# A change to a kernel

A Trainium2 kernel in Tile. Each change is traced through the code before it is run; then its result is given, and at the end why.

## The inputs

From the reference program:

~~~python
D_MODEL = 1024
BATCH = 1
SEQ = 2048
DEPTH = 1
CHUNK = 64
EPS = 1e-6
D_MLSTM = D_MODEL // 2
D_RGLRU = D_MODEL // 2
D_SSD = D_MODEL // 2
D_MIX = D_MLSTM + D_RGLRU + D_SSD
MLSTM_HEADS = 4
MLSTM_HEAD_DIM = D_MLSTM // MLSTM_HEADS
RGLRU_BLOCKS = 8
RGLRU_BLOCK_DIM = D_RGLRU // RGLRU_BLOCKS
RGLRU_C = 8.0
SSD_HEAD_DIM = 64
SSD_HEADS = D_SSD // SSD_HEAD_DIM
SSD_GROUPS = 2
SSD_STATE = 128
SSD_CONV_CH = D_SSD + 2 * SSD_GROUPS * SSD_STATE
CONV_WIDTH = 4
FFN_CONV_WIDTH = 3
D_FF = 2816
IN_SIZES = (D_MLSTM, D_MLSTM, MLSTM_HEADS, MLSTM_HEADS, D_RGLRU, D_RGLRU, D_SSD, SSD_CONV_CH, SSD_HEADS)
D_IN = D_MLSTM * 2 + MLSTM_HEADS * 2 + D_RGLRU * 2 + D_SSD + SSD_CONV_CH + SSD_HEADS
kernel_name = "hymba_mlstm_rglru_ssd_convffn_sandwich"
_first_inputs = setup_inputs
~~~

The reference program's inputs, by name, type and shape:

~~~text
x: float32 [1, 2048, 1024]
norm_mix_pre: float32 [1, 1024]
norm_mix_post: float32 [1, 1024]
norm_ffn_pre: float32 [1, 1024]
norm_ffn_post: float32 [1, 1024]
w_in: float32 [1, 1024, 3600]
conv_m_w: float32 [1, 4, 512]
conv_m_b: float32 [1, 512]
w_q_m: float32 [1, 4, 128, 128]
w_k_m: float32 [1, 4, 128, 128]
w_v_m: float32 [1, 4, 128, 128]
b_i_m: float32 [1, 4]
b_f_m: float32 [1, 4]
norm_m: float32 [1, 512]
conv_r_w: float32 [1, 4, 512]
conv_r_b: float32 [1, 512]
w_a_r: float32 [1, 8, 64, 64]
b_a_r: float32 [1, 512]
w_x_r: float32 [1, 8, 64, 64]
b_x_r: float32 [1, 512]
lam_r: float32 [1, 512]
conv_s_w: float32 [1, 4, 1024]
conv_s_b: float32 [1, 1024]
dt_bias_s: float32 [1, 8]
a_log_s: float32 [1, 8]
d_skip_s: float32 [1, 8]
norm_s: float32 [1, 512]
w_out: float32 [1, 1536, 1024]
w_up: float32 [1, 1024, 5632]
conv_f_w: float32 [1, 3, 5632]
conv_f_b: float32 [1, 5632]
w_down: float32 [1, 2816, 1024]
~~~

## The kernel

This version passes the check below. Parts that the changes do not touch are left out, as marked.

~~~python
import math
from contextlib import ExitStack
import concourse.bass as bass
import concourse.tile as tile
from concourse import mybir
from concourse.masks import make_identity
from concourse._compat import with_exitstack
F32 = mybir.dt.float32
F32R = mybir.dt.float32r
AF = mybir.ActivationFunctionType
ALU = mybir.AluOpType
P = 128
S = 2048
D = 1024
KT = D // P
TH = 1024
NHALF = S // TH
NCH = TH // P
DFF = 2816
NFF = DFF // P
# ... lines 21 to 29 left out
PRE_D, PRE_D_AT = [(i, j) for i in range(2) for j in range(11)], 20
PRE_B, PRE_U = 11, (8, 11, 14, 17)
# ... lines 32 to 37 left out
NA, ZX, W_AT, S_AT = 2, 5, 0, 1
# ... lines 39 to 41 left out
LAST_K = (3, 2, 4, 1, 0, 5, 9, 6, 8, 7, 11, 10)
# ... lines 43 to 54 left out
NPAR = _n
@with_exitstack
def tile_hymba_layer(ctx: ExitStack, tc: tile.TileContext, io, out, scr):
# ... lines 58 to 60 left out
    def c_tile(shape, name, dt=F32):
        return const.tile(shape, dt, name=name, tag=name)
# ... lines 63 to 65 left out
    def halves(n, k):
        return [c_tile([P, k, NCH], f"{n}{half}") for half in range(NHALF)]
    gt = halves("gt", 20)
    cs = halves("cs", 4)
# ... lines 70 to 79 left out
        nc.scalar.activation(junk, src, AF.Square, accum_out=ss)
        nc.scalar.activation(ss, ss, AF.Sqrt, scale=scale, bias=epst)
        nc.vector.reciprocal(ss, ss)
    def winograd_diffs(out, b11, b12, b21, b22):
        nc.vector.tensor_tensor(out[:, 0], b12, b11, op=ALU.subtract)
        nc.gpsimd.tensor_tensor(out[:, 2], b22, b12, op=ALU.subtract)
        nc.vector.tensor_tensor(out[:, 1], b22, out[:, 0], op=ALU.subtract)
        nc.vector.tensor_tensor(out[:, 3], out[:, 1], b21, op=ALU.subtract)
    def split3(pss, lhs, rhs, first, last):
        lh, ll = lhs
        rh, rl = rhs
        a = nc.tensor.matmul(pss, lh, rh, start=first, stop=False, skip_group_check=True)
        nc.tensor.matmul(pss, lh, rl, start=False, stop=False, skip_group_check=True)
        nc.tensor.matmul(pss, ll, rh, start=False, stop=last, skip_group_check=True)
        return a
    class Product:
        def __init__(self, hp, sp, rp, pu, src, nm, banks, raws=3, cs=4, cps=4):
# ... lines 97 to 103 left out
        def bank(self, nm):
            return self.pu.tile([P, 512], F32, name=nm, tag="pu", bufs=self.banks)
        def parts(self, pool, src, nm, tag, bufs, lo_eng):
            hi = pool.tile([P, 512], F32R, name=nm + "h", tag=tag, bufs=bufs)
            self.last = nc.scalar.activation(hi, src, AF.Copy).ins
            lo = pool.tile([P, 512], F32R, name=nm + "l", tag=tag, bufs=bufs)
            lo_eng.tensor_tensor(lo, src, hi.bitcast(F32), op=ALU.subtract)
            return hi, lo
        def sub(self, nm, a, b, op=ALU.subtract):
            t = self.rp.tile([P, 512], F32, name=nm, tag="T", bufs=self.raws + 2)
            nc.vector.tensor_tensor(t, a, b, op=op)
            return t
        def whole_block(self, name, pool, nm):
            hi, lo = (
                pool.tile([P, 4, 512], F32R, name=nm + name + q, tag="H" + name, bufs=2) for q in "hl"
# ... lines 119 to 122 left out
        def block(self, half, k, name, lo_eng, pool=None, raw=None):
            n = f"{self.nm}A{half}_{k}{name}"
            i, j = int(name[1]) - 1, int(name[2]) - 1
            rp, tag, bufs = raw or (self.rp, "T", self.raws + 2)
            r = rp.tile([P, 512], F32, name=n, tag=tag, bufs=bufs)
            t0 = half * TH + i * 512
# ... lines 129 to 134 left out
            hi, lo = self.H[k][name]
            nc.scalar.activation(hi, r, AF.Copy)
            lo_eng.tensor_tensor(lo, r, hi.bitcast(F32), op=ALU.subtract)
        def sums(self, half, k):
            n = f"{self.nm}S{half}_{k}"
            t0 = half * TH
# ... lines 141 to 144 left out
            a11, a12, a21, a22 = r1[:, 0:512], r2[:, 0:512], r1[:, 512:], r2[:, 512:]
            h = self.H[k]
            s1 = self.sub(n + "s1", a21, a22, ALU.add)
            h["s1"] = self.parts(self.sp("s1"), s1, n + "s1", "Hs1", 8, nc.gpsimd)
            s2 = self.sub(n + "s2", s1, a11)
            h["s2"] = self.parts(self.sp("s2"), s2, n + "s2", "Hs2", 8, nc.gpsimd)
            s4 = self.sub(n + "s4", a12, s2)
            h["s4"] = self.parts(self.sp("s4"), s4, n + "s4", "Hs4", 8, nc.vector)
            s3 = self.sub(n + "s3", a11, a21)
            h["s3"] = self.parts(self.sp("s3"), s3, n + "s3", "Hs3", 8, nc.gpsimd)
        def presum(self, half, k, pools, with_parts):
            (rp, rt, rb), (cp, ct, cb) = pools
            n = f"{self.nm}Q{half}_{k}"
            t0 = half * TH
            r = [rp.tile([P, 2, 512], F32, name=n + q, tag=rt, bufs=rb) for q in "ab"]
            for j in range(2):
                nc.sync.dma_start(r[j].rearrange("p a b -> p (a b)"), self.src[4 * j + k, :, t0 : t0 + TH])
            a11, a21, a12, a22 = r[0][:, 0], r[0][:, 1], r[1][:, 0], r[1][:, 1]
            if with_parts:
                for name, src in (("a11", a11), ("a12", a12), ("a22", a22)):
                    eng = nc.gpsimd if k % 2 else nc.vector
                    self.H[k][name] = self.parts(self.hp, src, n + name, "H" + name, 8, eng)
            c = cp.tile([P, 512], F32, name=n + "c", tag=ct, bufs=cb)
            nc.vector.tensor_tensor(c, a11, a21, op=ALU.subtract)
            nc.vector.tensor_tensor(a21, a21, a22, op=ALU.add)
            nc.vector.tensor_tensor(a11, a21, a11, op=ALU.subtract)
            nc.vector.tensor_tensor(a12, a12, a11, op=ALU.subtract)
            def store():
                for i, q in enumerate((a21, a11, c, a12)):
                    nc.sync.dma_start(self.summed[half, i, :, k], q)
            return store
        def summed_of(self, half, name):
            i = int(name[1]) - 1
            for q in range(2):
                r = self.rp.tile([P, 2, 512], F32, name=f"{self.nm}S{half}_{q}{name}r", tag="raw", bufs=self.raws)
                self.load = nc.sync.dma_start(r, self.summed[half, i, :, 2 * q : 2 * q + 2]).ins
                for j in range(2):
                    k = 2 * q + j
                    eng = nc.vector if k % 2 else nc.gpsimd
                    self.H[k][name] = self.parts(
                        self.sp(name), r[:, j], f"{self.nm}S{half}_{k}{name}", "H" + name, 8, eng
                    )
        def all_sums(self, half):
            t0 = half * TH
            pool = self.sp("s3")
            s3 = [None] * 4
            def entry(k, name, src, eng):
                self.H[k][name] = self.parts(self.sp(name), src, f"{self.nm}S{half}_{k}{name}", "H" + name, 8, eng)
            for k in (0, 1, 3, 2):
                n = f"{self.nm}S{half}_{k}"
                if k in (0, 3):
                    r = [self.rp.tile([P, 2, 512], F32, name=n + q, tag="raw", bufs=self.raws) for q in "ab"]
                    for j in range(2):
                        dst = r[j].rearrange("p a b -> p (a b)")
                        nc.sync.dma_start(dst, self.src[4 * j + k, :, t0 : t0 + TH])
                    (a11, a21), (a12, a22) = ((q[:, 0], q[:, 1]) for q in r)
                else:
                    a = []
                    for q in range(4):
                        t = pool.tile([P, 512], F32, name=f"{n}r{q}", tag="Hs3", bufs=8)
                        o = t0 + 512 * (q % 2)
                        nc.sync.dma_start(t, self.src[4 * (q // 2) + k, :, o : o + 512])
                        a.append(t)
                    a11, a21, a12, a22 = a
                nc.vector.tensor_tensor(a22, a21, a22, op=ALU.add)
                entry(k, "s1", a22, nc.gpsimd if k % 2 else nc.vector)
                if k in (0, 3):
                    nc.vector.tensor_tensor(a21, a11, a21, op=ALU.subtract)
                    s3[k] = a21
                else:
                    s3[k] = self.sub(n + "s3", a11, a21)
                nc.vector.tensor_tensor(a11, a22, a11, op=ALU.subtract)
                entry(k, "s2", a11, nc.gpsimd if k % 2 else nc.vector)
                nc.vector.tensor_tensor(a12, a12, a11, op=ALU.subtract)
                entry(k, "s4", a12, nc.vector)
                yield
# ... lines 221 to 227 stand in the diff
            nc.sync.dma_start(rb, w_ap[:, 2:4, :])
            b11, b21, b22, b12 = ra[:, 0], ra[:, 1], rb[:, 0], rb[:, 1]
            w = {}
            def ent(n, src):
                eng = nc.vector if n in on_dve else nc.gpsimd
                if self.wp1 is not None and n in (("T1", "T2") if sums_first else ("b11", "b21")):
                    w[n] = self.parts(self.wp1, src, nm + n, "w1", 4, eng)
                else:
                    w[n] = self.parts(tp, src, nm + n, "w", self.ws, eng)
# ... lines 237 to 252 stand in the diff
                ent("b21", b21)
            return w
        def last_unit(self, tp, w, nm, after):
            ca = tp.tile([P, TH], F32, name=nm + "ca", tag="c", bufs=self.cs)
            cb = tp.tile([P, TH], F32, name=nm + "cb", tag="c", bufs=self.cs)
            def product(wn, hn):
                pss = self.bank(nm + hn)
                for k in range(4):
                    sl = slice(k * P, (k + 1) * P)
                    split3(pss, (w[wn][0][:, sl], w[wn][1][:, sl]), self.H[k][hn], k == 0, k == 3)
                return pss
            def t(n):
                return (self.kp or tp).tile([P, 512], F32, name=nm + n, tag="cp", bufs=4)
            def step(dst, a, b, op=ALU.add):
                with tc.high_priority(offset=EVAC):
                    nc.vector.tensor_tensor(dst, a, b, op=op)
                return dst
            P1 = product("b11", "a11")
            p1 = t("p1")
            with tc.high_priority(offset=EVAC):
                nc.scalar.activation(p1, P1, AF.Copy)
            P2 = product("b21", "a12")
            step(ca[:, 0:512], P2, p1)
            P6 = product("T2", "s2")
            u2 = step(p1, P6, p1)
            P7 = product("T3", "s3")
            u3 = step(t("u3"), P7, u2)
            P4 = product("T4", "a22")
            step(ca[:, 512:], u3, P4, ALU.subtract)
            after(0, ca, cb)
            P5 = product("T1", "s1")
            step(cb[:, 512:], P5, u3)
            step(u2, P5, u2)
            after(1, ca, cb)
            P3 = product("b22", "s4")
            step(cb[:, 0:512], P3, u2)
            after(2, ca, cb)
            return ca, cb
        def unit(self, tp, w, nm, after=None, sums_first=False):
            H = self.H
            def product(pss, wn, hn, first):
                for k in range(4):
                    sl = slice(k * P, (k + 1) * P)
                    split3(pss, (w[wn][0][:, sl], w[wn][1][:, sl]), H[k][hn], first and k == 0, k == 3)
                done.append(hn)
            def keep(src, n2):
                c_ = (self.kp or tp).tile([P, 512], F32, name=nm + n2, tag="cp", bufs=self.cps)
                nc.scalar.activation(c_, src, AF.Copy)
                return c_
            done = []
            def step():
                if after is not None:
                    after(done[-1])
            ca = tp.tile([P, TH], F32, name=nm + "ca", tag="c", bufs=self.cs)
            cb = tp.tile([P, TH], F32, name=nm + "cb", tag="c", bufs=self.cs)
            if sums_first:
                Z, X, W, U, Y, V = (self.bank(nm + n) for n in "ZXWUYV")
# ... lines 310 to 321 left out
                with tc.high_priority(offset=EVAC):
                    p1 = keep(Y, "p1")
                u2 = (self.kp or tp).tile([P, 512], F32, name=nm + "u2", tag="cp", bufs=self.cps)
# ... lines 325 to 338 left out
            X, Y, Z, V = (self.bank(nm + n) for n in "XYZV")
            product(X, "b11", "a11", True)
            with tc.high_priority(offset=EVAC):
                p1 = keep(X, "p1")
# ... lines 343 to 350 left out
            with tc.high_priority(offset=EVAC):
                p5 = keep(Z, "p5")
            step()
            product(X, "T2", "s2", False)
            with tc.high_priority(offset=EVAC):
                u2 = keep(X, "u2")
# ... lines 357 to 362 left out
            with tc.high_priority(offset=EVAC):
                u3 = keep(X, "u3")
# ... lines 365 to 368 left out
    def conv(tp, c_, taps, bias, tail, half, nm, bufs=4):
        n = len(taps)
        u = tp.tile([P, TH], F32, name=nm, tag="c", bufs=bufs)
        nc.scalar.activation(u, c_, AF.Identity, scale=taps[n - 1], bias=bias)
        for sh in range(1, n):
            w_ = taps[n - 1 - sh]
            nc.vector.scalar_tensor_tensor(
                u[:, sh:], c_[:, 0 : TH - sh], w_, u[:, sh:], op0=ALU.mult, op1=ALU.add
            )
            if half > 0:
                nc.vector.scalar_tensor_tensor(
                    u[:, 0:sh], tail[:, n - 1 - sh :], w_, u[:, 0:sh], op0=ALU.mult, op1=ALU.add
                )
        if half < NHALF - 1:
            nc.vector.tensor_copy(tail, c_[:, TH - (n - 1) : TH])
        return u
    late = []
    def store_late(dst, src, eng=nc.sync):
# ... lines 387 to 396 left out
            return rg.tile([P, *dims], F32, name=nm, tag="cp", bufs=cps)
# ... lines 398 to 452 left out
        nc.scalar.activation(e, ax, AF.Exp, scale=-1.0)
# ... lines 454 to 471 left out
    def load_wo(k, raw=None):
        hp, np_ = wo_pool[:2]
        par = prep_pool[2]
        pool, tag, bufs = raw or ((np_, "nraw", 1) if k < 4 else (wo_pool[2], "raw", 2))
        src = pool.tile([P, D], F32, name=f"wor{k}", tag=tag, bufs=bufs)
# ... lines 477 to 490 left out
    def phase_i():
        c1 = ExitStack()
        ip = c1.enter_context(tc.tile_pool(name="ip", bufs=1))
        hx = ExitStack()
        hp = hx.enter_context(tc.tile_pool(name="hp", bufs=1, reuse_waits="tile", side="right"))
# ... lines 496 to 498 left out
        rp = cx.enter_context(tc.tile_pool(name="rp", bufs=1))
        px_ = ExitStack()
        pu = px_.enter_context(tc.tile_pool(name="pu", bufs=1, space=PSUM))
# ... lines 502 to 511 left out
        par = ip.tile([P, NPAR], F32, name="par", tag="par")
# ... lines 513 to 518 left out
        tails = ip.tile([P, 16, 3], F32, name="tails", tag="tails")
        prod = Product(hp, lambda n: sp, rp, pu, scr["hT"], "i", 6)
        prod.whole, prod.ws = True, 18
        def norm_tile(pool, tt, xt, bufs, blocks=None):
# ... lines 523 to 540 left out
            def store():
                nc.sync.dma_start(scr["hT"][:, :, tt * P : (tt + 1) * P].rearrange("k p t -> p k t"), hT)
# ... lines 543 to 550 left out
            def bank(n):
                return ps.tile([P, 512], F32, name=f"{n}{half}", tag=ptag, bufs=2 if ptag == "px" else 1)
# ... lines 553 to 626 left out
        def t_units(half, tp, tu, between=None, tail=None, w=None):
# ... lines 628 to 681 left out
            def weights(ci):
                src = io["win_n0"] if ci == 0 else io["win_n"][ci - 1]
                ncol = src.shape[2]
                w = []
                for kh in range(2):
                    nm = f"n{half}_{ci}{kh}"
                    hi, lo = place(nm + "h", ncol), place(nm + "l", ncol)
                    early = ci == chunks[0] or chunks[0] == half == 0
                    for q in range(2 if early else 1):
                        ks = slice(2 * q, 2 * q + 2) if early else slice(0, 4)
                        if early:
                            raw = rp.tile([P, 2, ncol], F32, name=f"{nm}r{q}", tag="raw", bufs=prod.raws)
                        else:
                            raw = pools[-1].tile([P, 4, ncol], F32, name=nm + "r", tag="nraw", bufs=rbufs)
                        nc.sync.dma_start(raw, src[:, kh * 4 + ks.start : kh * 4 + ks.stop])
                        nc.scalar.activation(hi[:, ks], raw, AF.Copy)
                        (nc.vector if half == 0 or early else nc.gpsimd).tensor_tensor(
                            lo[:, ks], raw, hi[:, ks].bitcast(F32), op=ALU.subtract
                        )
                    w.append((hi, lo))
                return w, ncol
# ... lines 703 to 738 left out
        def open_pool(ctx_, nm, side="left"):
            return ctx_.enter_context(tc.tile_pool(name=nm, bufs=1, reuse_waits="tile", side=side))
# ... lines 741 to 849 left out
    def prep(tt, ps, tag, bufs=2):
        bp, ident, _ = prep_pool
        def short(nm, dt=F32):
            return bp.tile([P, 4, P], dt, name=f"{nm}{tt}", tag="cp", bufs=CPS)
# ... lines 854 to 868 left out
        nc.scalar.activation(r, r, AF.Sqrt, scale=1.0 / P, bias=epst)
# ... lines 870 to 893 left out
    def out_weights():
        wo_pool.append(wo_ctx.enter_context(tc.tile_pool(name="wp", bufs=1, reuse_waits="tile", side="right")))
# ... lines 896 to 898 left out
    def phase_m(c1, hx, rest, psum, gates):
        mp = c1.enter_context(tc.tile_pool(name="mp", bufs=1, reuse_waits="tile"))
        cp = c1.enter_context(tc.tile_pool(name="mc", bufs=1, reuse_waits="tile"))
# ... lines 902 to 910 left out
            def tile(self, shape, dt, name, tag, bufs):
                if tag == "rw":
                    return bpp.tile(shape, dt, name=name, tag="c", bufs=4)
                if tag in ("r10", "r11", "mt"):
                    return bpp.tile(shape, dt, name=name, tag="cp", bufs=CPS)
                n = math.prod(shape[1:])
                v = self.big[0 : shape[0], self.used : self.used + n]
                self.used += n
                assert self.used <= D
                return v.rearrange("p (a b) -> p a b", a=shape[1]) if len(shape) == 3 else v
        ps = c1.enter_context(tc.tile_pool(name="pm", bufs=1, space=PSUM, reuse_waits="tile"))
        psum.append(ps)
        def bank(nm, tag, bufs=1):
            return ps.tile([P, 512], F32, name=nm, tag=tag, bufs=bufs)
        def t2(nm, shape, tag, bufs):
            return mp.tile(list(shape), F32, name=nm, tag=tag, bufs=bufs)
        def keep(nm, shape):
            return cp.tile(list(shape), F32, name=nm, tag=nm)
# ... lines 929 to 935 left out
        par = keep("mpar", [P, NPAR])
# ... lines 937 to 986 left out
        def mlstm_pre(h, g, loaded, st):
# ... lines 988 to 1000 left out
            W = t2(nm + "W", [P, 2], "Wk", 3)
# ... lines 1002 to 1202 left out
        first = []
# ... lines 1204 to 1213 left out
        def add(gen, n, p0, p1, then=None):
# ... lines 1215 to 1231 left out
    first = phase_i()
    NJ = NFF // 2
    NU = 8
    dram = ctx.enter_context(tc.tile_pool(name="dram", bufs=1, space=bass.MemoryType.DRAM))
    aS = dram.tile([NU, P, NJ, 7, P], F32, name="aS", tag="aS")
    W = {}
# ... lines 1238 to 1267 left out
    def phase_b(up_prod, first):
        ctx2 = ExitStack()
        bp = ctx2.enter_context(tc.tile_pool(name="bp", bufs=1, reuse_waits="tile"))
# ... lines 1271 to 1280 left out
        def mix(tt, y):
            pm = [up_prod.bank(f"mix{tt}_{n}") for n in range(2)]
            order = [(n, k) for n in range(2) for k in range(12)]
            if tt == 0:
                order = [(n, k) for k in range(12) for n in range(2)]
            if tt == NT - 1:
                order = [(n, k) for k in LAST_K for n in range(2)]
# ... lines 1288 to 1292 left out
        def post(tt, pm):
# ... lines 1294 to 1296 left out
            s2 = uh.tile([P, 1], F32, name=f"bs{tt}b", tag="bs", bufs=4)
# ... lines 1298 to 1325 left out
            nc.sync.dma_start(scr["h2T"][:, :, ts_].rearrange("k p t -> p k t"), hT)
        nxt = first
        NT = S // P
        posts = []
        pm = store = None
        for tt in range(NT):
            cur = nxt
# ... lines 1333 to 1337 left out
            rest = mix(tt, cur)
            prev, pm = pm, next(rest)
            if tt + 1 < NT:
                nxt = next(coming)
                for _ in rest:
                    pass
            if tt >= 1:
                posts.append(post(tt - 1, prev))
                next(posts[-1])
                next(posts[-1])
            for _ in rest:
                pass
            if store is not None:
                store()
                store = None
            if PRE_B <= tt < PRE_B + 4:
                store = up_prod.presum(0, tt - PRE_B, ((bp, "uraw", 2), (bp, "us", 1)), True)
        ctx2.close()
        wo_ctx.close()
        return posts[-1], post(NT - 1, pm)
    def phase_u(prod, post_14, post_15):
        c1 = ExitStack()
        up = c1.enter_context(tc.tile_pool(name="up", bufs=1, reuse_waits="tile"))
        us = {
            n: c1.enter_context(tc.tile_pool(name="u" + n, bufs=1, reuse_waits="tile"))
            for n in ("s3", "s4", "s2", "s1")
        }
        uw = c1.enter_context(tc.tile_pool(name="uw", bufs=1, reuse_waits="tile"))
        rp = c1.enter_context(tc.tile_pool(name="urp", bufs=1, reuse_waits="tile"))
        par = up.tile([P, 176], F32, name="upar", tag="upar")
        nc.sync.dma_start(par, io["par"][:, COLS["cfw"][0] : COLS["cfw"][0] + 176])
        ftail = up.tile([P, 2 * NFF, 2], F32, name="ftail", tag="ftail")
        prod.sp, prod.rp, prod.kp = us.get, rp, up
        def next_half(n):
            if n[0] == "s":
                prod.summed_of(1, n)
# ... lines 1374 to 1380 stand in the diff
        with tc.issue_after(prod.load):
            next(post_14, None)
        for n in ("s2", "s4", "s3"):
            prod.summed_of(0, n)
        def finish_b(n):
            if n == "s1":
                next(post_15)
            elif n == "s3":
                with tc.issue_after(prod.load):
                    next(post_15, None)
        def down_head():
            uh = prod.hp
            for j in range(NHEAD):
                r, t = (rp.tile([P, 4, 256], F32, name=f"d{n}{j}", tag="raw", bufs=prod.raws) for n in "rT")
                nc.sync.dma_start(r[:, 0:3], io["wdn"][0, j, :, 0:3])
                nc.sync.dma_start(t, scr["diffs"][0, j])
                wh, wl = (
                    [
                        uh.tile([P, 2, 256], F32R, name=f"d{n}{j}_{i}", tag=("Ha11", "Ha12")[j], bufs=8)
                        for i in range(4)
                    ]
                    for n in "hl"
                )
                for i, src in enumerate((r[:, 0:2], r[:, 2:3], t[:, 0:2], t[:, 2:4])):
                    n = src.shape[1]
                    nc.scalar.activation(wh[i][:, 0:n], src, AF.Copy)
                    nc.gpsimd.tensor_tensor(
                        wl[i][:, 0:n], src, wh[i][:, 0:n].bitcast(F32), op=ALU.subtract
                    )
                W[0, j] = [[w_[i // 2 if i < 3 else (i + 1) // 2][:, i % 2 if i < 3 else (i + 1) % 2] for i in range(7)]
                           for w_ in (wh, wl)]
                for u in range(2):
                    a = rp.tile([P, 7, P], F32, name=f"da{u}_{j}", tag="raw", bufs=prod.raws)
                    nc.sync.dma_start(a, aS[u, :, j])
                    n = ("s2", "s3")[u]
                    (h0, l0), (h1, l1) = (
                        [us[n].tile([P, 4, P], F32R, name=f"d{q}{u}_{j}_{i}", tag="H" + n, bufs=8) for q in "hl"]
                        for i in range(2)
                    )
                    nc.scalar.activation(h0[:, 0:3], a[:, 0:3], AF.Copy)
                    nc.gpsimd.tensor_tensor(l0[:, 0:3], a[:, 0:3], h0[:, 0:3].bitcast(F32), op=ALU.subtract)
                    nc.scalar.activation(h1, a[:, 3:7], AF.Copy)
                    nc.vector.tensor_tensor(l1, a[:, 3:7], h1.bitcast(F32), op=ALU.subtract)
                    A[0, u, j] = blocks_of(h0, 3) + blocks_of(h1, 4), blocks_of(l0, 3) + blocks_of(l1, 4)
        kept = {}
        def store_a(half, j, us_, slots, src, eng):
            dst = aS[4 * half + us_.start : 4 * half + us_.stop, :, j, slots, :]
            eng.dma_start(dst.rearrange("u p i t -> p u (i t)"), src)
        def operand(half, b, ug, h=slice(0, 4), eng=nc.sync):
            j = b % NJ
            n = h.stop - h.start
            v = ug.rearrange("p (u i t) -> p u i t", u=4, i=2)[:, h]
            if b < NJ:
                kept[j] = ug
                store_a(half, j, h, slice(0, 1), v[:, :, 0], eng)
                return None
            w = kept[j].rearrange("p (u i t) -> p u i t", u=4, i=2)[:, h]
            store_a(half, j, h, slice(1, 3), v.rearrange("p u i t -> p u (i t)"), eng)
            a11, a21, a12, a22 = w[:, :, 0], w[:, :, 1], v[:, :, 0], v[:, :, 1]
            c = rp.tile([P, n, P], F32, name=f"us{half}_{j}_{h.start}", tag="T", bufs=prod.raws + 2)
            nc.vector.tensor_tensor(c, a11, a21, op=ALU.subtract)
            nc.vector.tensor_tensor(a21, a21, a22, op=ALU.add)
            nc.vector.tensor_tensor(a11, a21, a11, op=ALU.subtract)
            nc.vector.tensor_tensor(a12, a12, a11, op=ALU.subtract)
            def store():
                for i, q in enumerate((a21, a11, c, a12)):
                    store_a(half, j, h, slice(3 + i, 4 + i), q, eng)
            return store
        def last(cur, nm, half, b):
            u = [prod.hp.tile([P, TH], F32, name=f"{nm}v{blk}", tag="c", bufs=prod.cs) for blk in (b, NFF + b)]
            def conv_part(c_, i, h):
                blk = (b, NFF + b)[i]
                w_ = [par[:, 3 * blk + k : 3 * blk + k + 1] for k in range(3)]
                hs = slice(h * 512, (h + 1) * 512)
                nc.scalar.activation(
                    u[i][:, hs], c_[:, hs], AF.Identity, scale=w_[2], bias=par[:, 132 + blk : 133 + blk]
                )
                for sh in (1, 2):
                    end = TH if h else 512
                    nc.vector.scalar_tensor_tensor(
                        u[i][:, h * 512 + sh : end], c_[:, h * 512 : end - sh], w_[2 - sh],
                        u[i][:, h * 512 + sh : end], op0=ALU.mult, op1=ALU.add,
                    )
                    if h == 0:
                        nc.vector.scalar_tensor_tensor(
                            u[i][:, 0:sh], ftail[:, blk, 2 - sh :], w_[2 - sh], u[i][:, 0:sh],
                            op0=ALU.mult, op1=ALU.add,
                        )
                        nc.vector.scalar_tensor_tensor(
                            u[i][:, 512 : 512 + sh], c_[:, 512 - sh : 512], w_[2 - sh], u[i][:, 512 : 512 + sh],
                            op0=ALU.mult, op1=ALU.add,
                        )
            def gate(h):
                hs = slice(h * 512, (h + 1) * 512)
                nc.vector.tensor_tensor(u[0][:, hs], u[0][:, hs], u[1][:, hs], op=ALU.mult)
                operand(half, b, u[0], slice(2 * h, 2 * h + 2), nc.gpsimd)()
            def after(n, ca, cb):
                if n == 0:
                    down_head()
                    conv_part(ca, 0, 1)
                    conv_part(ca, 0, 0)
                    nc.scalar.activation(u[0], u[0], AF.Gelu_apprx_tanh)
                elif n == 1:
                    conv_part(cb, 1, 1)
                else:
                    conv_part(cb, 1, 0)
                    gate(0)
                    gate(1)
            prod.last_unit(prod.hp, cur, nm, after)
            for j in range(NHEAD):
                for u in range(2):
                    products(0, u, (j,))
        def prediffs(ps_, j):
            r, t = (
                rp.tile([P, 4, 256], F32, name=f"p{ps_}_{j}{n}", tag="raw", bufs=prod.raws) for n in "rT"
            )
            nc.sync.dma_start(r, io["wdn"][ps_, j])
# ... lines 1498 to 1540 stand in the diff
        up_prod = Product(uh, None, None, pu, scr["h2T"], "u", 8, 4, 7)
        up_prod.summed = scr["summed"]
        phase_u(up_prod, *phase_b(up_prod, first))
    def phase_d():
        ctx2 = ExitStack()
        pools = {
            tag: ctx2.enter_context(tc.tile_pool(name="d" + tag, bufs=1, reuse_waits="tile"))
            for tag in ("W2", "W1", "gf", "y", "p1", "ss", "ssd_", "a", "k4", "A", "W0")
        }
        def tile_(shape, name, tag, bufs=1, dt=F32):
            return pools[tag].tile(shape, dt, name=name, tag=tag, bufs=bufs)
        AHEAD = 3
        raw = {}
        fin = {}
        def w_tiles(nm, j):
            tag, n = ("W0", 2) if j in (2, 3) else ("W1", NJ - 4) if j < NJ - 2 else ("W2", 2)
            return [tile_([P, 7, 256], nm + p, tag, 2 * n, F32R) for p in "hl"]
        def weights(ps_, j):
            nm = f"d{ps_}_{j}"
            wr = tile_([P, 4, 256], nm + "r", "k4", 4)
            T = tile_([P, 4, 256], nm + "T", "k4", 4)
            if (ps_, j) in PRE_D:
                nc.sync.dma_start(wr[:, 0:3], io["wdn"][ps_, j, :, 0:3])
                nc.sync.dma_start(T, scr["diffs"][ps_, j])
            else:
                nc.sync.dma_start(wr, io["wdn"][ps_, j])
                winograd_diffs(T, wr[:, 0], wr[:, 3], wr[:, 1], wr[:, 2])
            wh, wl = w_tiles(nm, j)
            nc.scalar.activation(wh[:, 0:3], wr[:, 0:3], AF.Copy)
            nc.gpsimd.tensor_tensor(wl[:, 0:3], wr[:, 0:3], wh[:, 0:3].bitcast(F32), op=ALU.subtract)
            nc.scalar.activation(wh[:, 3:7], T, AF.Copy)
            nc.vector.tensor_tensor(wl[:, 3:7], T, wh[:, 3:7].bitcast(F32), op=ALU.subtract)
            W[ps_, j] = blocks_of(wh), blocks_of(wl)
        def load(ps_, u, j):
            a = tile_([P, 7, P], f"e{ps_}_{u}_{j}a", "a", 3)
            nc.sync.dma_start(a, aS[u, :, j])
            raw[ps_, u, j] = a
        def tokens(ps_, u, j):
            cn = f"e{ps_}_{u}_{j}"
            a = raw.pop((ps_, u, j))
            ah = tile_([P, 7, P], cn + "h", "A", 8, dt=F32R)
            al = tile_([P, 7, P], cn + "l", "A", 8, dt=F32R)
            nc.scalar.activation(ah, a, AF.Copy)
            nc.vector.tensor_tensor(al, a, ah.bitcast(F32), op=ALU.subtract)
            A[ps_, u, j] = blocks_of(ah), blocks_of(al)
        def prefetch(u):
            us = slice(2 * u * P, 2 * (u + 1) * P)
# ... lines 1588 to 1624 left out
        def finish(ps_, u, banks):
            un = f"e{ps_}_{u}"
            R1, R2, R6, R5, R3, R7, R4 = [banks[i // 2][:, i % 2] for i in range(7)]
            p1 = tile_([P, 256], un + "p1", "p1")
# ... lines 1629 to 1690 left out
        def prepare(i):
            if i < len(seq) and seq[i] in place:
                n = place[seq[i]]
                if n + 1 < len(todo):
                    load(*todo[n + 1])
                ps_, u, j = todo[n]
                if ps_ == 0 and u == 0:
                    weights(0, j)
                if ps_ == 0 and u == 1 and j in W_AGAIN:
                    weights(0, W_AGAIN.index(j))
                tokens(ps_, u, j)
# ... lines 1702 to 1707 left out
        for i, (ps_, u, j) in enumerate(seq):
# ... lines 1709 to 1723 left out
        for st in pending:
# ... lines 1725 to 1738 left out
    par = np.concatenate(
        [
            cols(g["norm_mix_pre"]), cols(g["norm_ffn_pre"]),
            taps(g["conv_m_w"]), cols(g["conv_m_b"]),
            taps(g["conv_r_w"]), cols(g["conv_r_b"]), cols(g["b_a_r"]), cols(g["b_x_r"]), cols(g["lam_r"]),
            taps(g["conv_s_w"]), cols(g["conv_s_b"]),
# ... lines 1745 to 1768 left out
    wup_u = pairs(g["w_up"][0].reshape(D, 2, NFF, P).transpose(0, 2, 1, 3))
    wdn = g["w_down"][0].reshape(2, NFF // 2, P, 2, 2, 256).transpose(3, 1, 2, 4, 0, 5)
    wdn = wdn.reshape(2, NFF // 2, P, 4, 256)[:, :, :, [0, 1, 3, 2], :]
# ... lines 1772 to 1792 left out
def _program(arrays):
# ... lines 1794 to 1796 left out
    io = {
        k: nc.dram_tensor(f"in_{k}_dram", a.shape, mybir.dt.from_np(a.dtype), kind="ExternalInput").ap()
        for k, a in arrays.items()
    }
    out = nc.dram_tensor("out_0_dram", (S, D), F32, kind="ExternalOutput").ap()
    with _tile.TileContext(nc) as tc:
        with tc.tile_pool(name="scr", bufs=1, space=bass.MemoryType.DRAM) as dp:
# ... lines 1804 to 1807 left out
                "gate": dp.tile([S, D], F32, name="gate", tag="gate"),
                "yn": dp.tile([S, D], F32, name="yns", tag="yns"),
                "yrT": dp.tile([4, P, S], F32, name="yrT", tag="yrT"),
                "summed": dp.tile([NHALF, 4, P, 4, 512], F32, name="summed", tag="summed"),
                "diffs": dp.tile([2, NFF // 2, P, 4, 256], F32, name="diffs", tag="diffs"),
# ... lines 1813 to 1826 left out
~~~

## The check

Each version is built for the chip and then run in the instruction-level simulator with its race detector on. The run must end, and the outputs must be finite and agree with the reference within bounds. A version can fail by a data race, a semaphore race, a deadlock, NaN or inf, wrong values, a read of memory that it has not written, or a refusal by the build. The simulator fills memory that was never written with NaN and refuses most reads of bytes that still belong to an earlier tile. Tile gives a tile its slot at its first write; tiles of one tag take their slots in the order in which the code first writes them, while other ready work may be reordered; a deadlock over slots is found when the kernel is built.

## Change 1, to the kernel above

~~~diff
--- before.py
+++ after.py
@@ -221,7 +221,7 @@
             for k in (0, 1, 3, 2):
                 entry(k, "s3", s3[k], nc.vector if k % 2 else nc.gpsimd)
             yield
-        def weights(self, tp, w_ap, nm, sums_first=False, on_dve=()):
+        def weights(self, tp, w_ap, nm, sums_first=False, on_dve=(), diffs=None, save=None):
             ra = self.rp.tile([P, 2, 512], F32, name=nm + "ra", tag="raw", bufs=self.raws)
             nc.sync.dma_start(ra, w_ap[:, 0:2, :])
             rb = self.rp.tile([P, 2, 512], F32, name=nm + "rb", tag="raw", bufs=self.raws)
@@ -237,16 +237,26 @@
             if not sums_first:
                 ent("b11", b11)
                 ent("b21", b21)
-            T1 = self.sub(nm + "T1", b12, b11)
-            T2 = self.sub(nm + "T2", b22, T1)
-            T4 = self.sub(nm + "T4", T2, b21)
+            def loaded(i):
+                t = self.rp.tile([P, 512], F32, name=f"{nm}T{i + 1}", tag="T", bufs=self.raws + 2)
+                nc.sync.dma_start(t, diffs[:, i])
+                return t
+            if diffs is not None:
+                T1, T2, T4 = (loaded(i) for i in (0, 1, 3))
+            else:
+                T1 = self.sub(nm + "T1", b12, b11)
+                T2 = self.sub(nm + "T2", b22, T1)
+                T4 = self.sub(nm + "T4", T2, b21)
             if not sums_first:
                 ent("T4", T4)
             ent("T1", T1)
             ent("T2", T2)
             ent("b22", b22)
-            T3 = self.sub(nm + "T3", b22, b12)
+            T3 = self.sub(nm + "T3", b22, b12) if diffs is None else loaded(2)
             ent("T3", T3)
+            if save is not None:
+                for i, t in enumerate((T1, T2, T3, T4)):
+                    nc.sync.dma_start(save[:, i], t)
             if sums_first:
                 ent("b11", b11)
                 ent("T4", T4)
@@ -1374,7 +1384,8 @@
             else:
                 for k in range(4):
                     prod.block(1, k, n, nc.gpsimd if k % 2 else nc.vector)
-        w = prod.weights(uw, io["wup_u"][0], "uw0_0", False, ("b21", "b22"))
+        wT = dram.tile([NFF, P, 4, 512], F32, name="wT", tag="wT")
+        w = prod.weights(uw, io["wup_u"][0], "uw0_0", False, ("b21", "b22"), save=wT[0])
         prod.summed_of(0, "s1")
         with tc.issue_after(prod.last):
             next(post_15)
@@ -1498,43 +1509,265 @@
             winograd_diffs(t, r[:, 0], r[:, 3], r[:, 1], r[:, 2])
             return lambda: nc.sync.dma_start(scr["diffs"][ps_, j], t)
         order = [b for j in range(NJ) for b in (j, NJ + j)]
-        store = sums_ = None
-        for half in range(NHALF):
-            for at, b in enumerate(order):
-                nm = f"u{half}_{b}"
-                for st in (store, sums_):
-                    if st is not None:
-                        st()
-                store = sums_ = None
-                if PRE_D_AT <= half * NFF + at < PRE_D_AT + len(PRE_D):
-                    store = prediffs(*PRE_D[half * NFF + at - PRE_D_AT])
-                if half == 0 and at in PRE_U:
-                    store = prod.presum(1, PRE_U.index(at), ((rp, "raw", prod.raws), (rp, "T", prod.raws + 2)), False)
-                after = next_half if half == 0 and b == NFF - 1 else finish_b if half + b == 0 else None
-                res = []
-                sums_first = half == (b < NFF - 1) and b in (0, NFF - 1)
-                nxt = half * NFF + at + 1
-                cur = w
-                if nxt < NHALF * NFF:
-                    h2, b2 = nxt // NFF, order[nxt % NFF]
-                    w = prod.weights(
-                        uw, io["wup_u"][b2], f"uw{h2}_{b2}", h2 == (b2 < NFF - 1) and b2 in (0, NFF - 1),
-                        ("T4",) if h2 == (b2 < NFF - 1) and b2 in (0, NFF - 1) else (),
+        N = NHALF * NFF
+        W_ = {0: w}
+        def where(n):
+            half, at = divmod(n, NFF)
+            return half, at, order[at], f"u{half}_{order[at]}"
+        def sums_first(n):
+            return n in (NFF - 1, NFF)
+        def prepare(n):
+            half, _, b, _ = where(n)
+            first = sums_first(n)
+            W_[n] = prod.weights(
+                uw, io["wup_u"][b], f"uw{half}_{b}", first, ("T4",) if first else (),
+                wT[b] if half else None, None if half else wT[b],
+            )
+        def conv_taps(half, u, c, blk, sh):
+            w_ = par[:, 3 * blk + 2 - sh : 3 * blk + 3 - sh]
+            if half:
+                nc.vector.scalar_tensor_tensor(u, c[:, 2 - sh : 2 - sh + TH], w_, u, op0=ALU.mult, op1=ALU.add)
+            else:
+                nc.vector.scalar_tensor_tensor(
+                    u[:, sh:], c[:, 2 : 2 + TH - sh], w_, u[:, sh:], op0=ALU.mult, op1=ALU.add
+                )
+        def c_tile(nm):
+            return prod.hp.tile([P, TH + 2], F32, name=nm, tag="c", bufs=prod.cs)
+        def unit_events(n, at):
+            half, pos, b, nm = where(n)
+            t0, t1 = 28 * n, 28 * (n + 1)
+            st = {}
+            dve, act = nc.vector.tensor_tensor, nc.scalar.activation
+            def step(bk, wn, hn, first, k):
+                if first and k == 0:
+                    st[bk] = prod.bank(nm + bk)
+                sl = slice(k * P, (k + 1) * P)
+                w = W_[n][wn]
+                split3(st[bk], (w[0][:, sl], w[1][:, sl]), prod.H[k][hn], first and k == 0, k == 3)
+            for q, (bk, wn, hn, first) in enumerate((
+                ("X", "b11", "a11", True), ("Y", "b21", "a12", True), ("V", "T4", "a22", True),
+                ("Z", "T1", "s1", True), ("X", "T2", "s2", False), ("Z", "b22", "s4", False),
+                ("X", "T3", "s3", False),
+            )):
+                for k in range(4):
+                    at(t0 + 4 * q + k, step, bk, wn, hn, first, k)
+            def keep(name, bk):
+                st[name] = prod.kp.tile([P, 512], F32, name=nm + name, tag="cp", bufs=prod.cps)
+                act(st[name], st[bk], AF.Copy)
+            def c_of(i):
+                name, blk = ("ca", "cb")[i], (b, NFF + b)[i]
+                st[name] = c_tile(nm + name)
+                if half:
+                    act(st[name][:, 0:2], ftail[:, blk, :], AF.Copy)
+            def evac(name, h, x, y, op=ALU.add):
+                dve(st[name][:, 2 + 512 * h : 514 + 512 * h], st[x], st[y], op=op)
+            at(t0 + 4, keep, "p1", "X")
+            at(t0 + 9.4, c_of, 0)
+            at(t0 + 9.5, evac, "ca", 0, "Y", "p1")
+            at(t0 + 16, keep, "p5", "Z")
+            at(t0 + 20, keep, "u2", "X")
+            at(t0 + 24.1, c_of, 1)
+            at(t0 + 24.2, evac, "cb", 0, "Z", "u2")
+            at(t1, keep, "u3", "X")
+            at(t1, evac, "cb", 1, "X", "p5")
+            at(t1 + 0.8, evac, "ca", 1, "u3", "V", ALU.subtract)
+            def conv0(i):
+                name, blk = ("ca", "cb")[i], (b, NFF + b)[i]
+                st["u", i] = prod.hp.tile([P, TH], F32, name=f"{nm}v{blk}", tag="c", bufs=prod.cs)
+                act(
+                    st["u", i], st[name][:, 2:], AF.Identity, scale=par[:, 3 * blk + 2 : 3 * blk + 3],
+                    bias=par[:, 132 + blk : 133 + blk],
+                )
+            def tap(i, sh):
+                conv_taps(half, st["u", i], st[("ca", "cb")[i]], (b, NFF + b)[i], sh)
+            def tails():
+                for i in range(2):
+                    act(ftail[:, (b, NFF + b)[i], :], st[("ca", "cb")[i]][:, TH:], AF.Copy)
+            def gelu():
+                act(st["u", 0], st["u", 0], AF.Gelu_apprx_tanh)
+            def gate():
+                dve(st["u", 0], st["u", 0], st["u", 1], op=ALU.mult)
+            at(t1 + 1.0, conv0, 1)
+            at(t1 + 2.8, conv0, 0)
+            if half == 0:
+                at(t1 + 4.6, tails)
+            at(t1 + 4.4, tap, 1, 1)
+            at(t1 + 6.3, tap, 1, 2)
+            at(t1 + 8.3, tap, 0, 1)
+            at(t1 + 10.2, tap, 0, 2)
+            at(t1 + 13, gelu)
+            at(t1 + 15.2, gate)
+            for t, f in operand_steps(half, b, st):
+                at(t1 + t, f)
+        def operand_steps(half, b, st):
+            j = b % NJ
+            h = slice(0, 4)
+            def view(u):
+                return u.rearrange("p (u i t) -> p u i t", u=4, i=2)
+            def keep():
+                kept[j] = st["u", 0]
+                store_a(half, j, h, slice(0, 1), view(kept[j])[:, :, 0], nc.sync)
+            def blocks():
+                w, v = view(kept[j]), view(st["u", 0])
+                return w[:, :, 0], w[:, :, 1], v[:, :, 0], v[:, :, 1]
+            def store_blocks():
+                store_a(half, j, h, slice(1, 3), view(st["u", 0]).rearrange("p u i t -> p u (i t)"), nc.sync)
+            def s3():
+                a11, a21, _, _ = blocks()
+                st["c"] = rp.tile([P, 4, P], F32, name=f"us{half}_{j}", tag="T", bufs=prod.raws + 2)
+                nc.vector.tensor_tensor(st["c"], a11, a21, op=ALU.subtract)
+            def s1():
+                _, a21, _, a22 = blocks()
+                nc.vector.tensor_tensor(a21, a21, a22, op=ALU.add)
+            def s2():
+                a11, a21, _, _ = blocks()
+                nc.vector.tensor_tensor(a11, a21, a11, op=ALU.subtract)
+            def s4():
+                a11, _, a12, _ = blocks()
+                nc.vector.tensor_tensor(a12, a12, a11, op=ALU.subtract)
+            def store_sums():
+                a11, a21, a12, _ = blocks()
+                for i, q in enumerate((a21, a11, st["c"], a12)):
+                    store_a(half, j, h, slice(3 + i, 4 + i), q, nc.sync)
+            if b < NJ:
+                return [(17, keep)]
+            return [(17, store_blocks), (17.2, s3), (18.2, s1), (19.2, s2), (22, s4), (25, store_sums)]
+        def weight_events(n, at):
+            half, pos, b, _ = where(n)
+            nm = f"uw{half}_{b}"
+            t0 = 28 * (n - 1)
+            w = W_[n] = {}
+            st = {}
+            def load():
+                for name, ks in (("ra", slice(0, 2)), ("rb", slice(2, 4))):
+                    st[name] = rp.tile([P, 2, 512], F32, name=nm + name, tag="raw", bufs=prod.raws)
+                    nc.sync.dma_start(st[name], io["wup_u"][b, :, ks])
+                st.update(b11=st["ra"][:, 0], b21=st["ra"][:, 1], b22=st["rb"][:, 0], b12=st["rb"][:, 1])
+            def load_t():
+                for i in (3, 0, 1, 2):
+                    t = rp.tile([P, 512], F32, name=f"{nm}T{i + 1}", tag="T", bufs=prod.raws + 2)
+                    nc.sync.dma_start(t, wT[b, :, i])
+                    st[f"T{i + 1}"] = t
+            def diff(name, x, y):
+                st[name] = prod.sub(nm + name, st[x], st[y])
+            def store_t(*which):
+                for i in which:
+                    nc.sync.dma_start(wT[b, :, i - 1], st[f"T{i}"])
+            def hi(name):
+                w[name] = [
+                    uw.tile([P, 512], F32R, name=nm + name + q, tag="w", bufs=prod.ws) for q in "hl"
+                ]
+                nc.scalar.activation(w[name][0], st[name], AF.Copy)
+            def lo(name, eng):
+                eng.tensor_tensor(w[name][1], st[name], w[name][0].bitcast(F32), op=ALU.subtract)
+            at(t0 - 28 + (9 if aux(n - 3) else 2), load)
+            early = 5 if sums_first(n) else 0
+            if half:
+                at(t0 - 28 + 21, load_t)
+            else:
+                at(t0 + 1.7 - early, diff, "T1", "b12", "b11")
+                at(t0 + 2.4 - early, diff, "T2", "b22", "T1")
+                at(t0 + 3.1 - early, diff, "T4", "T2", "b21")
+                at(t0 + 12.2 - 2 * early, diff, "T3", "b22", "b12")
+                at(t0 + 5.1, store_t, 1, 2, 4)
+                at(t0 + 13.1, store_t, 3)
+            names = ("T1", "T2", "b22", "T3", "b11", "T4", "b21") if early else (
+                "b11", "b21", "T4", "T1", "T2", "b22", "T3"
+            )
+            for i, (name, th, tl) in enumerate(zip(
+                names, (-1, 2.5, 5, 7, 11, 15, 19), (0, 4.0, 6.2, 8.2, 12.1, 16.5, 20.2)
+            )):
+                at(t0 + th, hi, name)
+                at(t0 + tl, lo, name, nc.vector if i else nc.gpsimd)
+        def aux(n):
+            half, at = divmod(n, NFF)
+            if half == 0 and at in PRE_U:
+                return "sums", PRE_U.index(at)
+            if 0 <= n - PRE_D_AT < len(PRE_D):
+                return "diffs", PRE_D[n - PRE_D_AT]
+            return None
+        def aux_events(n, at):
+            t0 = 28 * n
+            kind, q = aux(n)
+            nm = f"x{n}"
+            st = {}
+            def raw(name):
+                st[name] = rp.tile([P, 4, 256], F32, name=nm + name, tag="raw", bufs=prod.raws)
+                return st[name]
+            if kind == "diffs":
+                ps_, j = q
+                def load():
+                    nc.sync.dma_start(raw("r"), io["wdn"][ps_, j])
+                def make():
+                    r, t = st["r"], raw("t")
+                    winograd_diffs(t, r[:, 0], r[:, 3], r[:, 1], r[:, 2])
+                def store():
+                    nc.sync.dma_start(scr["diffs"][ps_, j], st["t"])
+            else:
+                k = q
+                def halves(t):
+                    t = t.rearrange("p a b -> p (a b)")
+                    return t[:, 0:512], t[:, 512:]
+                def load():
+                    for j, name in enumerate("rt"):
+                        nc.sync.dma_start(
+                            raw(name).rearrange("p a b -> p (a b)"), prod.src[4 * j + k, :, TH : 2 * TH]
+                        )
+                def make():
+                    (a11, a21), (a12, a22) = halves(st["r"]), halves(st["t"])
+                    c = st["c"] = rp.tile([P, 512], F32, name=nm + "c", tag="T", bufs=prod.raws + 2)
+                    nc.vector.tensor_tensor(c, a11, a21, op=ALU.subtract)
+                    nc.vector.tensor_tensor(a21, a21, a22, op=ALU.add)
+                    nc.vector.tensor_tensor(a11, a21, a11, op=ALU.subtract)
+                    nc.vector.tensor_tensor(a12, a12, a11, op=ALU.subtract)
+                def store():
+                    (a11, a21), (a12, a22) = halves(st["r"]), halves(st["t"])
+                    for i, x in enumerate((a21, a11, st["c"], a12)):
+                        nc.sync.dma_start(prod.summed[1, i, :, k], x)
+            at(t0 + 17.5, load)
+            at(t0 + 26, make)
+            at(t0 + 28 + 3, store)
+        def steady(first, end):
+            ev = []
+            def at(t, f, *args):
+                ev.append((t, len(ev), f, args))
+            for n in range(first, end):
+                unit_events(n, at)
+                if aux(n):
+                    aux_events(n, at)
+            for n in range(first + 1, end + 1):
+                weight_events(n, at)
+            with tc.manual_schedule():
+                for _, _, f, args in sorted(ev, key=lambda e: e[:2]):
+                    f(*args)
+        def single(n, after):
+            half, at, b, nm = where(n)
+            store = None
+            if aux(n):
+                store = prediffs(*aux(n)[1]) if aux(n)[0] == "diffs" else None
+            if n + 1 not in W_:
+                prepare(n + 1)
+            res = []
+            for c_, blk in zip(prod.unit(prod.hp, W_[n], nm, after, sums_first(n)), (b, NFF + b)):
+                res.append(
+                    conv(
+                        prod.hp, c_, [par[:, 3 * blk + k : 3 * blk + k + 1] for k in range(3)],
+                        par[:, 132 + blk : 133 + blk], ftail[:, blk, :], half, f"{nm}v{blk}", prod.cs,
                     )
-                if nxt == NHALF * NFF:
-                    last(cur, nm, half, b)
-                    continue
-                for c_, blk in zip(prod.unit(prod.hp, cur, nm, after, sums_first), (b, NFF + b)):
-                    res.append(
-                        conv(
-                            prod.hp, c_, [par[:, 3 * blk + k : 3 * blk + k + 1] for k in range(3)],
-                            par[:, 132 + blk : 133 + blk], ftail[:, blk, :], half, f"{nm}v{blk}", prod.cs,
-                        )
-                    )
-                ug, uv = res
-                nc.scalar.activation(ug, ug, AF.Gelu_apprx_tanh)
-                nc.vector.tensor_tensor(ug, ug, uv, op=ALU.mult)
-                sums_ = operand(half, b, ug, eng=nc.gpsimd if half and at == NFF - 2 else nc.sync)
+                )
+            ug, uv = res
+            nc.scalar.activation(ug, ug, AF.Gelu_apprx_tanh)
+            nc.vector.tensor_tensor(ug, ug, uv, op=ALU.mult)
+            sums_ = operand(half, b, ug)
+            for st in (store, sums_):
+                if st is not None:
+                    st()
+        single(0, finish_b)
+        steady(1, NFF - 1)
+        single(NFF - 1, next_half)
+        single(NFF, None)
+        steady(NFF + 1, N - 1)
+        last(W_[N - 1], where(N - 1)[3], 1, where(N - 1)[2])
         c1.close()
     pu = ctx.enter_context(tc.tile_pool(name="puu", bufs=1, space=PSUM, reuse_waits="tile"))
     with tc.tile_pool(name="uh", bufs=1, reuse_waits="tile") as uh:
~~~

### Trace

1. Hunks in order.
 - `weights` gains `diffs` and `save`. With `diffs` it loads T1, T2, T4 and T3 into tag "T" from DRAM, and with `save` it stores the four.
 - A DRAM tile `wT` [22, 128, 4, 512] is added, and the first weights save `wT[0]`.
 - The unit loop becomes `single(0)`, `steady(1, 21)`, `single(21)`, `single(22)`, `steady(23, 43)` and `last(W_[43])`. `steady` sorts closures by time inside `tc.manual_schedule()`.
 - Tags touched: "raw" (4), "T" (6), "w" (`prod.ws`), "cp" (4), "c" (7, now up to TH+2 wide), "pu" (8). `ftail`, `aS`, `summed` and `diffs` are touched too.

2. Is every `wT[b]` written before it is read? `order` is 0, 11, 1, 12, ..., 10, 21. Entry 0 is saved by the first call. Entry 11 is saved by `prepare(1)`, since `n + 1 not in W_` holds at n=0. `steady(1, 21)` runs `weight_events` for 2..21, whose `store_t(1, 2, 4)` and `store_t(3)` cover the other 20. Reads are `prepare(22)` (b=0), `prepare(23)` (b=11) and `load_t` for 24..43. Index i holds T(i+1) on both sides: `wT[b, :, i - 1]` against `st[f"T{i + 1}"]`. `wT` is a Tile DRAM tile like `aS`, so its accesses are ordered. Closed.

3. Which units take the sums first? Formerly `half == (b < NFF - 1) and b in (0, NFF - 1)`: half 0 with b=21 (n=21) and half 1 with b=0 (n=22). `n in (NFF - 1, NFF)` is the same set. Both run as `single`, and n=21 still gets `next_half`.

4. Is any weight closure run before its source exists? Take n=2, t0=28. Load runs at 2; b11 hi at 27; T1, T2, T4 differences at 29.7, 30.4, 31.1; T4 hi at 33; T1 hi at 35; T3 difference at 40.2 and hi at 47.
 For n=21, t0=560 and `early`=5: T1 at 556.7 against hi at 559, T4 at 558.1 against 575, T3 at 562.2 against 567. The stores at 565.1 and 573.1 follow the differences.
 For n=24, the loads come at 625 and 637, and the first T hi (T4) at 649. All are in order, and the formulas match the old ones.

5. Does the seven-product arithmetic hold? X receives P1 (`first` True), is kept as p1 at t0+4, then accumulates P6 and P7. So u2 is P1+P6 and u3 adds P7. Z holds P5, kept at t0+16, then adds P3 from t0+20. Results: ca0 = Y+p1, ca1 = u3-V, cb0 = Z+u2, cb1 = X+p5. These are the sums of `last_unit`. Only k=0 of a new bank starts with `first`, and groups stand in separate banks, so no start clears another group's written bits, which by the Trainium skill's page "PSUM — Partial Sum Buffer" are cleared over the whole bank. At a tie such as t0+16, the X step writes another bank than the p5 read of Z. Tile orders same-bank pairs.

6. PSUM slots: four banks per unit. Y goes at 9.5, Z at 24.2, X at t1 and V at t1+0.8, so eight suffice. "cp": p1 4..9.5, p5 16..28, u2 20..24.2, u3 28..28.8. At most two are live, below four.

7. Could "raw" deadlock in the fixed order? With aux in every slot s, weights load at +9 because of `9 if aux(n - 3) else 2`. By then the old ra is free (b21 lo at +4), the aux t is stored (+3), and aux r is done. Only the old rb is live, until b22 lo at +16.5. Three are free and two are taken. At 17.5 the aux r has two free slots and t at 26 takes the last. For sums at n=8, both r and t come at 17.5, after 16.5, filling exactly four; slot 9 loads at +9 after their store at +3. Without aux the load at +2 sees two live and takes two. This relies on slots coming from a free pool rather than strict rotation, which is how Tile allocates.

8. "T": half 0 allocates T1, T2, T4 at 1.7 to 3.1, T3 at 12.2, perhaps c at 17.2 and aux c at 26. The last uses are 8.2, 12.1, 6.2, 20.2, 25 and 31. Even six per slot never meets a live predecessor. In half 1 four come at +21, after T3's lo at 20.2, with at most one c live: five of six.

9. "w": 14 tiles per unit. At +2.5 there are 14 of the current unit plus four new: 18. At +5 b11 (last step +3) is gone: 12+6. At +7 the step of b21 k=3 ties, but units are appended before weights, so it is emitted first: 10+8. At 11, 15 and 19 the count is again 18. The value of `prod.ws` for `up_prod` stands in lines left out; phase i sets 18. A smaller default could deadlock, but the printed lines do not show it.

10. "c": in slot n+2 the kept u0(n), ca, cb, u1 and u0 are live at 2.8: five. cb goes at 6.3, and ca(n+2) arrives at 9.4: five again, of seven. The width adds 8 bytes a slot before padding; the total cannot be formed.

11. Are columns 0:2 of a `c_tile` read unwritten in half 0? `conv0` reads `[:, 2:]`, the taps read `c[:, 2 : 2 + TH - sh]`, and `tails` reads `[:, TH:]`. None touches them. In half 1 `c_of` copies `ftail` first, and taps read from 2-sh, which is token -sh. `ftail` is written by `tails` for units 1..20 and by `conv` for 0 and 21, covering all 44 blocks. `last` reads block 21, written by `single(21)`.

12. Down operand: `keep` stores slot 0 at 17 after `gate` at 15.2. Odd units store slots 1..2, then c, s1, s2, s4, as in `operand`. `kept[0]` comes from `single(0)` before unit 11 needs it, and unit 42 leaves `kept[10]` for `last`.

13. Auxiliary coverage: sums at 8, 11, 14, 17; diffs at 20 in the first steady, 21 and 22 in singles, 23..41 in the second. All 22 are made. Half-1 `summed` is complete before `next_half`.

14. Engines: GpSimd gets only SBUF operands (b11 lo, one winograd difference). Evacuations have one PSUM input each. The local `c_tile` and `halves` shadow outer names but are called with matching arguments.

15. Weighing: no printed line gives a fault. The riskiest new access is the half-1 read of `wT`, closed by the saves of all 22 entries in half 0. The residual risks are the unseen `ws`, against a peak of 18, and the SBUF total. The forecast is that it will pass.

Verdict before the run: it passes the check (chance of passing: 73 in 100).

### Result

The version passed the check. It also gave the right result on a Trainium2 chip.

## Why change 1 passed

A near version produced NaN or inf:

~~~text
NonfiniteError: diffs_64 has 131072 nan elements, 100%
~~~

From that version to this one:

~~~diff
--- before.py
+++ after.py
@@ -1734,5 +1734,5 @@
             for n in range(first, end):
                 unit_events(n, at)
-                if aux(n) and n < end - 1:
+                if aux(n):
                     aux_events(n, at)
             for n in range(first + 1, end + 1):
~~~

The fragile place is coverage of scratch across the seams between `steady` and `single`. All 22 pairs of `PRE_D` must be stored to `scr["diffs"]`: n=20 in `steady(1, NFF - 1)`, n=21 and 22 in `single`, and n=23 to 41 in the second `steady`. The line that keeps it right is `if aux(n):`. It also covers n=20, the last unit of the first `steady`. Its load, make and store sort at 577.5, 586 and 591, and the store lies beyond that unit's 28 steps (560 to 588), yet `for _, _, f, args in sorted(ev, key=lambda e: e[:2])` emits every event before `single(NFF - 1, next_half)`.

The near version's `n < end - 1` drops exactly that unit. In the second `steady` end-1 is 42, where `aux` returns None, so nothing else is lost. `PRE_D[0]` is (0, 0), so `scr["diffs"][0, 0]` was never stored: 128 × 4 × 256 = 131072 elements, the message's count. The reader is likely `nc.sync.dma_start(t, scr["diffs"][0, j])` in `down_head`, or the same load in `weights` of phase d; the message names only the tensor.

The deciding rule is from the check's statement: never-written memory holds NaN. No printed line outside this change computes that entry instead.

The trace in hindsight. The forecast was right. Step 13 decided it: one pair in the first `steady`, two in singles and 19 in the second make 22, and it names n=20, the one that the near version loses. Step 15 ranked `wT` as the riskiest access instead; step 2 had closed that.

Step 14 is false in "b11 lo": for n=21 `nc.vector if i else nc.gpsimd` gives GpSimd the lo of T1, the first of the reordered names, and `prepare` also sends other residuals there. The operands are still in SBUF.

Step 9 counts both tiles of a pair at the hi, but a lo takes its slot at its own first write. At +2.5 the count is therefore 17, and 18 is first reached at +6.2; the peak of 18 stands. In step 12, "unit 11" is block 11, which is unit n=1.

Steps 9 and 10 rested on left-out lines, for `prod.ws` and the space total. The pass settles both, and the slot-order assumption of step 7, for the build.

To carry over. When a loop is split into scheduled ranges and single steps, list for each scratch entry which range stores it, above all at the last index of each range, and confirm that events timed past the range's end are still emitted.
